# A change to a kernel

A Trainium2 kernel in Tile. Each change is traced through the code before it is run; then its result is given, and at the end why.

## The inputs

From the reference program:

~~~python
D_MODEL = 1024
BATCH = 1
SEQ = 512
DEPTH = 2
N_MIXERS = 4
EPS = 1e-6
Q_BLOCK = 128
D_FF = 4 * D_MODEL
DSA_HEADS = 8
DSA_HEAD_DIM = D_MODEL // DSA_HEADS
IDX_HEADS = 8
IDX_DIM = 64
TOPK_MAX = 256
DSA_IN = 3 * D_MODEL + IDX_HEADS * IDX_DIM + IDX_DIM + IDX_HEADS
CONV_WIDTH = 31
MLA_HEADS = 16
MLA_Q_LORA = 384
MLA_KV_LORA = 256
MLA_NOPE = 64
MLA_ROPE = 32
MLA_V = 64
ROPE_THETA = 10000.0
MLA_IN = MLA_Q_LORA + MLA_KV_LORA + MLA_ROPE
GDN_HEADS = 8
GDN_DK = 128
GDN_DV = 128
GDN_CONV = 4
GDN_CHUNK = 64
GDN_HK = GDN_HEADS * GDN_DK
GDN_HV = GDN_HEADS * GDN_DV
GDN_IN = 2 * GDN_HK + 2 * GDN_HV + 2 * GDN_HEADS
kernel_name = 'hybrid_dsa_conformer_mla_gdn_trunk'
_first_inputs = setup_inputs
_narrow_inputs = setup_inputs
~~~

The reference program's inputs, by name, type and shape:

~~~text
x: float32 [1, 512, 1024]
norm_mix_g: float32 [2, 1024]
norm_mlp_g: float32 [2, 1024]
final_g: float32 [1024]
mlp_w1: float32 [2, 1024, 4096]
mlp_w2: float32 [2, 4096, 1024]
dsa_w_in: float32 [1, 1024, 3656]
dsa_idx_k_g: float32 [1, 64]
dsa_idx_k_b: float32 [1, 64]
dsa_w_out: float32 [1, 1024, 1024]
conv_w_pw1: float32 [1, 1024, 2048]
conv_b_pw1: float32 [1, 2048]
conv_w_dw: float32 [1, 31, 1024]
conv_b_dw: float32 [1, 1024]
conv_ln_g: float32 [1, 1024]
conv_ln_b: float32 [1, 1024]
conv_w_pw2: float32 [1, 1024, 1024]
conv_b_pw2: float32 [1, 1024]
mla_w_in: float32 [0, 1024, 672]
mla_q_norm_g: float32 [0, 384]
mla_w_uq: float32 [0, 384, 1536]
mla_kv_norm_g: float32 [0, 256]
mla_w_ukv: float32 [0, 256, 2048]
mla_w_out: float32 [0, 1024, 1024]
gdn_w_in: float32 [0, 1024, 4112]
gdn_conv_w: float32 [0, 4, 3072]
gdn_a_log: float32 [0, 8]
gdn_dt_bias: float32 [0, 8]
gdn_o_norm_g: float32 [0, 128]
gdn_w_out: float32 [0, 1024, 1024]
~~~

## The kernel

This version passes the check below. Parts that the changes do not touch are left out, as marked.

~~~python
from contextlib import ExitStack
from itertools import islice
import concourse.bass as bass
import concourse.tile as tile
from concourse import mybir
from concourse.masks import make_identity
from concourse._compat import with_exitstack
F32 = mybir.dt.float32
F32R = mybir.dt.float32r
AF = mybir.ActivationFunctionType
OP = mybir.AluOpType
PSUM = bass.MemoryType.PSUM
PE = mybir.EngineType.PE
ACT = mybir.EngineType.Activation
DVE = mybir.EngineType.DVE
P = 128
S = 512
D = 1024
KC = D // P
NB = S // P
DFF = 4096
H = 8
IH = 8
ID = 64
TOPK = 128
TAPS = 31
PAD = TAPS - 1
EPS = 1e-6
NEG = -3.0e38
TAKEN = -3.3e38
CUT = -3.2e38
TAPS0 = ((3, 5), (2, 7), (3, 7), (3, 6), (4, 9), (4, 7), (6, 1), (6, 2))
TAPS1 = {5: (6, 5), 6: (6, 2), 7: (6, 3)}
ASIDE = (0, 6, 7)
WHOLE = 5
ROW = 512
FILL = 64
HS = S // 2
LATE = ((4, 5, 6), (0, 2, 3, 7), (1,))
# ... lines 40 to 47 left out
):
    nc = tc.nc
    small = ctx.enter_context(tc.tile_pool(name="small", bufs=1))
    const = ctx.enter_context(tc.tile_pool(name="const", bufs=1))
    resid = ctx.enter_context(tc.tile_pool(name="resid", bufs=1))
    wraw = ctx.enter_context(tc.tile_pool(name="wraw", bufs=2))
    tmp = ctx.enter_context(tc.tile_pool(name="tmp", bufs=3))
    acc = ctx.enter_context(tc.tile_pool(name="acc", bufs=4, space=PSUM))
    def whole(n):
        return -(-4 * n // ROW) * ROW // 4
    def rows(w):
        return w.rearrange("(k p) c -> p k c", p=P)
    def load(w, k0, kn, c0, cn):
        t = wraw.tile([P, kn, cn], F32, tag="wraw", name="wraw")
        nc.sync.dma_start(t, rows(w)[:, k0:k0 + kn, c0:c0 + cn])
        return t
    wsplit = []
    def split(src, eng=None, pool=None, tag="w", bufs=None):
        a, b = src.shape[1], src.shape[2]
        hi, lo = ((pool or wsplit[-1]).tile([P, whole(a * b)], F32R, tag=tag + x, name=tag + x, bufs=bufs)
                  [:, :a * b].rearrange("p (a b) -> p a b", a=a) for x in ("hi", "lo"))
        nc.scalar.activation(hi, src, AF.Copy)
        (eng or nc.vector).tensor_sub(lo, src, hi.bitcast(F32))
        return hi, lo
    def mm3(ps, wh, wl, xh, xl, start, stop):
        nc.tensor.matmul(ps, wh, xh, start=start, stop=False)
        nc.tensor.matmul(ps, wh, xl, start=False, stop=False)
        nc.tensor.matmul(ps, wl, xh, start=False, stop=stop)
    def table(func, src):
        t = small.tile([P, 8], F32, tag="v", name="table", bufs=3)
        nc.scalar.activation(t[:, 0:1], src[:, 0:1], func)
    def bank(name="mm"):
        return acc.tile([P, S], F32, tag="mm", name=name)
    def proj(w, x2, eng=None, off=0):
        raws, pools = {}, {}
        def unit(j, kh):
            i = (j + off) // 2
            j0, j1 = max(2 * i - off, 0), min(2 * i - off + 2, KC)
            if i not in raws:
                if len(raws) > 1:
                    raws.pop(next(iter(raws)))
                raws[i] = load(w, 0, KC, j0 * P, (j1 - j0) * P)
            return split(raws[i][:, kh * 4:kh * 4 + 4, (j - j0) * P:(j - j0 + 1) * P], eng, pools.get(j),
                         bufs=4 if j in pools else None)
        def block(js, cs=slice(0, S), kept=None, pss=None, ks=range(KC), first=True, last=True):
            kept = {} if kept is None else kept
            pss = pss or [bank() for _ in js]
            for n, k in enumerate(ks):
                kh = k // 4
                for j in js:
                    if (j, kh) not in kept:
                        kept[j, kh] = unit(j, kh)
                xh, xl = x2[k]
                for j, ps in zip(js, pss):
                    hi, lo = kept[j, kh]
                    mm3(ps[:, cs], hi[:, k % 4, :], lo[:, k % 4, :], xh[:, cs], xl[:, cs],
                        first and n == 0, last and n == len(ks) - 1)
            return pss
        block.unit, block.pools = unit, pools
        return block
    ones_d = small.tile([P, FILL // 4], F32, name="ones_d")
    nc.gpsimd.memset(ones_d, 1.0 / D)
    ident = const.tile([P, P], F32, name="ident")
    make_identity(nc, ident)
    ones = const.tile([P, P], F32, name="ones")
    nc.gpsimd.memset(ones, 1.0)
    ones_p = const.tile([P, P], F32, name="ones_p")
    nc.gpsimd.memset(ones_p, 1.0 / P)
    mhalf = small.tile([P, 8], F32, name="mhalf")
    nc.gpsimd.memset(mhalf, -0.5)
    pm0 = small.tile([P, 2 * KC], F32, name="pm0")
    pv = const.tile([P, P], F32, name="pv")
    cw = const.tile([P, 2 * P], F32, name="cw")[:, :KC * TAPS].rearrange("p (c t) -> p c t", t=TAPS)
    hT_all = resid.tile([P, KC, S], F32, name="hT")
    hT = [hT_all[:, c] for c in range(KC)]
    ghi = [resid.tile([P, S], F32R, name=f"ghi{c}") for c in range(KC)]
    glo = [resid.tile([P, S], F32R, name=f"glo{c}") for c in range(KC)]
    g2 = list(zip(ghi, glo))
    vecs = {}
    def vec(name, c=0):
        if name == "mix":
            return pm0[:, c:c + 1]
        return pv[:, vecs[name] + c:vecs[name] + c + 1]
    def scaled(c, g, src=None, cs=slice(0, S)):
        src = hT[c][:, cs] if src is None else src
        nc.scalar.activation(ghi[c][:, cs], src, AF.Copy, scale=g)
        nc.vector.scalar_tensor_tensor(glo[c][:, cs], src, g, ghi[c][:, cs].bitcast(F32),
                                       op0=OP.mult, op1=OP.subtract)
    def inv_root(ps, n, scale, name):
        v = small.tile([P, 8], F32, tag="v", name="v", bufs=3)
        nc.vector.tensor_scalar(v[:, :n], ps, scale, EPS, op0=OP.mult, op1=OP.add)
        r = small.tile([P, 8], F32, tag=name, name=name, bufs=1)
        nc.gpsimd.tensor_tensor(r[:, :n], v[:, :n], mhalf[:, :n], op=OP.pow)
        return r[:, :n]
    def broadcast(cols, n, ps):
        dg = tmp.tile([P, NB, P], F32, tag="sq", name="diag")
        for b in range(n):
            nc.vector.tensor_scalar(dg[:, b, :], ident, cols[:, b:b + 1], None, op0=OP.mult)
            nc.tensor.matmul(ps[:, b * P:(b + 1) * P], ones, dg[:, b, :], start=True, stop=True)
        t = tmp.tile([P, S], F32, tag="rmsb", name="rmsb", bufs=1)
        nc.scalar.activation(t[:, :n * P], ps[:, :n * P], AF.Copy)
        return t
    def rms_start():
        return [tmp.tile([P, S], F32, tag="ss", name="ss", bufs=1), {}]
    def rms_add(st, c, cs=slice(0, S)):
        sq = tmp.tile([P, S], F32, tag="sq", name="sq")
        nc.scalar.activation(sq[:, cs], hT[c][:, cs], AF.Square)
        ss, seen = st
        if cs.start not in seen:
            seen[cs.start] = sq
        elif seen[cs.start] is not None:
            nc.gpsimd.tensor_add(ss[:, cs], seen[cs.start][:, cs], sq[:, cs])
            seen[cs.start] = None
        else:
            nc.gpsimd.tensor_add(ss[:, cs], ss[:, cs], sq[:, cs])
    def rms_cols(st, ps=None):
        ps = ps or bank("rms_ps")
        for b in range(NB):
            nc.tensor.matmul(ps[:, b:b + 1], st[0][:, b * P:(b + 1) * P], ones[:, 0:1], start=True, stop=True)
        return inv_root(ps[:, :NB], NB, 1.0 / D, "rms")
    w_in = dsa_w_in[0]
    with tc.tile_pool(name="wsplit_att", bufs=5) as ws, \
            tc.tile_pool(name="att", bufs=1) as att, \
            tc.tile_pool(name="att_ps", bufs=2, space=PSUM) as att_ps:
        wsplit.append(ws)
        def lg():
            return att_ps.tile([P, S], F32, tag="lg", name="lg")
        def misc():
            return att_ps.tile([P, S], F32, tag="misc", name="misc")
        tri = att.tile([P, P], F32, name="tri")
# ... lines 178 to 181 left out
        ki_h = att.tile([P, S], F32R, name="ki_h")
        ki_l = att.tile([P, S], F32R, name="ki_l")
        wi = small.tile([P, NB, IH], F32, name="wi")
        score = [None] + [att.tile([P, (i + 1) * P], F32, name=f"score{i}") for i in range(1, NB)]
        def ev():
            return att.tile([P, S], F32, tag="ev", name="ev", bufs=3)
        pr = {kind: proj(w_in[:, c0:c0 + D], g2, nc.gpsimd, off=1) for kind, c0 in (("k", D), ("q", 0))}
        def evac2(ps, th, tl, cs=slice(0, S), eng=nc.vector):
            f = ev()[:, cs]
            nc.vector.tensor_mul(f, ps[:, cs], rrow[0][:, cs])
            nc.scalar.activation(th, f, AF.Copy)
            eng.tensor_sub(tl, f, th.bitcast(F32))
        qi, rrow = [], []
        def q_end(j):
            qh = att.tile([P, S - P], F32R, tag="qh", name="qh", bufs=4)
            ql = att.tile([P, S - P], F32R, tag="ql", name="ql", bufs=4)
            evac2(q_ps[j], qh, ql, slice(P, S))
            qi.append((qh, ql))
        vps, v_raw = {}, {}
        def v_parts(half, kb):
            ws = {}
            for k, b in kb:
                if k not in ws:
# ... lines 205 to 210 left out
                    if k == KC - 1:
                        v_raw.clear()
                if b not in vps:
                    vps[b] = bank(f"vps{b}")
                hi, lo = ws[k]
                tb = slice(b * P, (b + 1) * P)
                mm3(vps[b], ghi[k][:, tb], glo[k][:, tb], hi[:, 0, :], lo[:, 0, :], k == 0, k == KC - 1)
                yield
        def v_all(ks):
            return [(k, b) for k in ks for b in range(NB)]
        with tc.tile_pool(name="setup", bufs=1) as setup:
            warm = small.tile([P, 8], F32, name="warm")
            nc.scalar.activation(warm, mhalf, AF.Copy)
            idle = setup.tile([P, 2 * P], F32, name="idle")
            nc.vector.memset(idle, 0.0)
            idle_ps = lg()
            for _ in range(3):
                nc.tensor.matmul(idle_ps[:, :2 * P], idle[:, :P], idle, start=True, stop=True)
            vm = setup.tile([2 * KC, P], F32, name="vm")
            nc.scalar.dma_start(vm, norm_mix_g.rearrange("l (c p) -> (l c) p", p=P))
# ... lines 231 to 233 left out
            for i in range(4):
                xs.append(setup.tile([P, NB, 2 * P], F32, name=f"xs{i}"))
                nc.sync.dma_start(xs[i], xv[:, :, i * 2 * P:(i + 1) * 2 * P])
                t = setup.tile([P, whole(2 * nx)], F32, name=f"xw{i}")
                xw.append(t[:, :2 * nx].rearrange("p (k c) -> p k c", k=2))
                nc.scalar.dma_start(xw[i], rows(w_in)[:, 2 * i:2 * i + 2, 3 * D:])
            vr = setup.tile([P, P], F32, name="vr")
            nc.gpsimd.memset(vr, 0.0)
            n = 0
            for name, a in (("ikg", dsa_idx_k_g), ("ikb", dsa_idx_k_b)):
# ... lines 244 to 253 left out
            cwr = setup.tile([TAPS, D], F32, name="cwr")
# ... lines 255 to 259 left out
            def stream(k):
                hi, lo = split(xw[k // 2][:, k % 2:k % 2 + 1, 2 * P:], nc.gpsimd, setup, "xw", 2)
                hi, lo = hi[:, 0, :], lo[:, 0, :]
                first, last = k == 0, k == KC - 1
                mm3(k_ps[:nkw], hi[:, 2 * P:], lo[:, 2 * P:], ghi[k], glo[k], first, last)
                for j in range(2):
                    js = slice(j * P, (j + 1) * P)
                    mm3(q_ps[j][:, P:], hi[:, js], lo[:, js], ghi[k][:, P:], glo[k][:, P:], first, last)
            for c in range(KC):
                ps = (lg if c == 2 else misc)()
                for b in range(NB):
                    nc.tensor.transpose(ps[:, b * P:(b + 1) * P],
# ... lines 272 to 282 left out
            ssq = small.tile([P, NB, 4], F32, name="ssq")
            for i in range(4):
                for b in range(NB):
                    sq = tmp.tile([P, S], F32, tag="sq", name="sq")
                    nc.scalar.activation(sq[:, :2 * P], xs[i][:, b, :], AF.Square, accum_out=ssq[:, b, i:i + 1])
            ss = small.tile([P, NB], F32, name="ss0")
            nc.vector.reduce_sum(ss, ssq, axis=mybir.AxisListType.X)
            rcol = inv_root(ss, NB, 1.0 / D, "rms")
            rrow.append(broadcast(rcol, NB, misc()))
            pv_ps = misc()
            nc.tensor.transpose(pv_ps[:, :P], vr, ident)
            nc.vector.tensor_copy(pv, pv_ps[:, :P])
            def q_rest(j):
                q_ps.append(lg())
                for k2 in range(0, KC, 2):
                    hi, lo = split(xw[k2 // 2][:, :, (j - 2) * P:(j - 1) * P], None, setup, "xv", 2)
                    for z in range(2):
                        k = k2 + z
                        mm3(q_ps[j][:, P:], hi[:, z, :], lo[:, z, :], ghi[k][:, P:], glo[k][:, P:],
                            k == 0, k == KC - 1)
            q_end(0)
# ... lines 304 to 307 left out
            kt = setup.tile([P, whole(NB * nkw)], F32, name="kt")[:, :NB * nkw].rearrange("p (b d) -> p b d", b=NB)
            nc.vector.tensor_mul(kt, kt_ps, rcol.unsqueeze(2).to_broadcast([P, NB, nkw]))
            mu = small.tile([P, NB], F32, name="mu")
            nc.vector.reduce_sum(mu, kt[:, :, :ID], axis=mybir.AxisListType.X)
            nc.vector.tensor_scalar(mu, mu, 1.0 / ID, None, op0=OP.mult)
            kc = setup.tile([P, NB, ID], F32, name="kc")
            nc.vector.tensor_sub(kc, kt[:, :, :ID], mu.unsqueeze(2).to_broadcast([P, NB, ID]))
            ksq = setup.tile([P, NB, ID], F32, name="ksq")
            nc.vector.tensor_mul(ksq, kc, kc)
            var = small.tile([P, NB], F32, name="var")
            nc.vector.reduce_sum(var, ksq, axis=mybir.AxisListType.X)
            kr = inv_root(var, NB, 1.0 / ID, "kr")
            kn = ev().rearrange("p (b r d) -> p b r d", b=NB, r=2)
            for r in range(2):
                nc.vector.tensor_mul(kn[:, :, r, :], kc, kr.unsqueeze(2).to_broadcast([P, NB, ID]))
            nc.vector.tensor_scalar(wi, kt[:, :, ID:], IH ** -0.5 * ID ** -0.5, None, op0=OP.mult)
            q_rest(2)
            q_rest(3)
# ... lines 326 to 336 left out
            kif = ev()
            nc.vector.tensor_scalar(kif, kn_ps, vec("ikg"), vec("ikb"), op0=OP.mult, op1=OP.add)
            nc.scalar.activation(ki_h, kif, AF.Copy)
            nc.vector.tensor_sub(ki_l, kif, ki_h.bitcast(F32))
# ... lines 341 to 343 left out
        with tc.tile_pool(name="heads", bufs=1) as heads:
            vh, vl, v3 = [], [], []
            def v_end():
# ... lines 347 to 349 left out
                for b in range(NB):
                    if b == NB - 1:
                        f = heads.tile([P, S], F32, tag="v3", name="v3")
# ... lines 353 to 357 left out
                    th = heads.tile([P, S], F32R, tag=f"vh{b}", name="vh")
                    tl = heads.tile([P, S], F32R, tag=f"vl{b}", name="vl")
# ... lines 360 to 364 left out
            def slot(kind, h, part):
                return heads.tile([P, S], F32R, tag=f"{kind}{h % 4}{part}", name=f"{kind}{part}")
            def qk_block(kind, h):
                th, tl = slot(kind, h, "h"), slot(kind, h, "l")
                evac2(pr[kind]([h])[0], th, tl, eng=nc.gpsimd)
                qk[kind, h] = th, tl
            with tc.tile_pool(name="idx", bufs=2) as idx:
                def scores(j):
                    qh, ql = qi[j]
                    for i in range(1, NB):
# ... lines 375 to 380 left out
                        for r, sp in enumerate(sps):
                            h = (2 * j + r + IH // 2) % IH
                            w = wi[:, i, h:h + 1]
                            if j + r == 0:
                                nc.vector.tensor_scalar(score[i], sp[:, :n], 0.0, w, op0=OP.max, op1=OP.mult)
                            else:
                                rl = idx.tile([P, S], F32, tag="rl", name="rl", bufs=2)
                                nc.scalar.activation(rl[:, :n], sp[:, :n], AF.Relu)
                                nc.vector.scalar_tensor_tensor(score[i], rl[:, :n], w, score[i],
                                                               op0=OP.mult, op1=OP.add)
                            yield
                def topk(rounds):
                    for _ in rounds:
                        m8s = []
                        for i in range(1, NB):
                            m8s.append(small.tile([P, 8], F32, tag=f"m8{i}", name="m8", bufs=2))
                            nc.vector.max(m8s[-1], score[i])
                        for i in range(1, NB):
                            nc.vector.match_replace(score[i], m8s[i - 1], score[i], TAKEN)
                with tc.manual_schedule(engines={PE}):
                    between = islice(v0, 13)
                    for j in range(IH // 2):
                        for _ in scores(j):
                            next(between, None)
                    for i in range(1, NB):
                        nc.vector.tensor_add(score[i][:, i * P:], score[i][:, i * P:], tri)
# ... lines 407 to 416 left out
                for i in range(1, NB):
                    nc.vector.tensor_scalar(score[i], score[i], CUT, NEG, op0=OP.is_gt, op1=OP.mult)
                bias = [tri] + score[1:]
            with tc.tile_pool(name="att_p", bufs=2) as att_p:
                probs, oT = {}, {}
                def soft(h):
                    kh, kl = qk["k", h]
                    qh, ql = qk["q", h]
                    nm = small.tile([P, NB], F32, tag="nm", name="nm", bufs=2)
                    sm = small.tile([P, NB], F32, tag="sm", name="sm", bufs=2)
                    pm = []
                    for i in range(NB):
# ... lines 429 to 431 left out
                        nw = max(n, 2 * P)
                        mm3(lp[:, :nw], qh[:, q], ql[:, q], kh[:, :nw], kl[:, :nw], True, True)
                        pt = att_p.tile([P, n], F32, tag=f"p{i}", name="p")
                        nc.vector.tensor_tensor_reduce(pt, lp[:, :n], bias[i], op0=OP.add, op1=OP.min,
                                                       scale=-(P ** -0.5), scalar=3.0e38, accum_out=nm[:, i:i + 1])
                        nc.scalar.activation(pt, pt, AF.Exp, bias=nm[:, i:i + 1], scale=-1.0,
                                             accum_out=sm[:, i:i + 1])
                        pm.append(pt)
                    rs = small.tile([P, NB], F32, tag="rs", name="rs", bufs=2)
                    nc.vector.reciprocal(rs, sm)
                    for i in range(NB):
                        nc.vector.tensor_scalar(pm[i], pm[i], rs[:, i:i + 1], None, op0=OP.mult)
                    probs[h] = pm
                def apply(h):
# ... lines 446 to 448 left out
                    for j in range(NB):
# ... lines 450 to 453 left out
                        if j < NB - 1:
                            th = att_p.tile([P, n], F32R, tag=f"pth{j}", name="pth", bufs=1)
                            tl = att_p.tile([P, n], F32R, tag=f"ptl{j}", name="ptl", bufs=1)
                            nc.scalar.activation(th, tp[:, :n], AF.Copy)
                            nc.vector.tensor_sub(tl, tp[:, :n], th.bitcast(F32))
                            mm3(op[:, j * P:], vh[j][:, hc], vl[j][:, hc], th, tl, j == 0, False)
                        else:
                            tf = att_p.tile([P, n], F32, tag="ptf", name="ptf", bufs=1)
                            nc.scalar.activation(tf, tp[:, :n], AF.Copy)
                            nc.tensor.matmul(op[:, j * P:], v3[0][:, hc], tf, start=False, stop=True)
                    if h < 4:
                        th = heads.tile([P, S], F32R, name=f"oh{h}")
                        tl = heads.tile([P, S], F32R, name=f"ol{h}")
                    else:
                        th, tl = slot("q", h, "h"), slot("q", h, "l")
                    nc.scalar.activation(th, op, AF.Copy)
# ... lines 470 to 472 left out
                def wo(j, ks):
                    for k in ks:
                        kh = k // 4
                        if kh not in wo_raw:
                            wo_raw[kh] = load(dsa_w_out[0], kh * 4, 4, 0, S)
                        if j not in wo_ps:
                            wo_ps[j] = bank()
                        if (j, kh) not in wo_units:
                            wo_units[j, kh] = split(wo_raw[kh][:, :, j * P:(j + 1) * P], nc.gpsimd)
                        hi, lo = wo_units[j, kh]
                        mm3(wo_ps[j], hi[:, k % 4, :], lo[:, k % 4, :], *oT[k], k == 0, k == KC - 1)
                soft(0)
                soft(1)
# ... lines 486 to 520 left out
                def wo_end(c, ps):
                    nc.vector.tensor_add(hT[c], ps, hT[c])
                    scaled(c, vec("mlp", c))
                    rms_add(st, c)
# ... lines 525 to 530 left out
    def strassen(pool, y, first_xs, v, u, dbank, rr):
        xs = [[t[:, 2 * i:2 * i + 2] for i in range(4)] for t in first_xs]
        xs += [[pool.tile([P, 5, HS], F32R, name=f"x{part}{i}") for i in range(4)] for part in "hl"]
        xop, vs = {}, {}
        for i in range(4):
            for z, name in enumerate(("b11", "d1")):
                xop[name, i] = xs[0][i][:, z], xs[1][i][:, z]
            for z, name in enumerate(("b21", "b22", "e2", "e3", "e4")):
                xop[name, i] = xs[2][i][:, z], xs[3][i][:, z]
        def parts(src, hi, lo):
            nc.scalar.activation(hi, src, AF.Copy)
            nc.vector.tensor_sub(lo, src, hi.bitcast(F32))
        def hidden(j, ps):
            i = j // 2
            r = tmp.tile([P, S], F32, tag="sq", name="hr")
            nc.vector.scalar_tensor_tensor(r, ps, 0.0, rr[0], op0=OP.max, op1=OP.mult)
            r = r.rearrange("p (h t) -> p h t", h=2)
            if j % 2 == 0:
                vi = vs[i] = v(i)
                nc.scalar.activation(vi[:, 0:3:2], r, AF.Square)
                nc.vector.tensor_sub(vi[:, 1], vi[:, 0], vi[:, 2])
                parts(vi[:, :2], xs[0][i], xs[1][i])
            else:
                vi, ui = vs[i], u(i)
                nc.scalar.activation(ui[:, :2], r, AF.Square)
                nc.vector.scalar_tensor_tensor(ui[:, 2], ui[:, 1], -1.0, vi[:, 1], op0=OP.mult, op1=OP.subtract)
                nc.vector.tensor_sub(ui[:, 3], ui[:, 1], vi[:, 2])
                nc.vector.scalar_tensor_tensor(ui[:, 4], ui[:, 2], -1.0, ui[:, 0], op0=OP.mult, op1=OP.subtract)
                parts(ui, xs[2][i], xs[3][i])
        def down(w, fresh=False, complete=lambda t, half: None, amid=lambda: None):
            def raw(r, k, tag=None):
                t = (pool if tag else wraw).tile([P, 4, S], F32, tag=tag or "wraw", name="wraw", bufs=2)
                nc.sync.dma_start(t, rows(w)[:, k:KC:2, r * S:(r + 1) * S])
                return t
            a = {"a11": raw(0, 0), "a21": raw(1, 0), "a22": raw(1, 1, "wd")}
            banks, seen = {}, set()
            def product(bk, wn, xn, start):
                for k in range(4):
                    if wn == "a22" and k == 2:
                        amid()
                    hi, lo = split(a[wn][:, k:k + 1, :])
                    xh, xl = xop[xn, k]
                    for z in range(2):
                        if (bk, z) not in banks:
                            banks[bk, z] = bank(bk) if bk == "al" else dbank(bk)
                        zs = slice(z * P, (z + 1) * P)
                        for n, (l, m) in enumerate(((xh, hi), (xl, hi), (xh, lo))):
                            nc.tensor.matmul(banks[bk, z], l[:, zs], m[:, 0, :], start=start and k == n == 0,
                                             stop=k == 3 and n == 2, skip_group_check=not start)
            def to(bk, t, half, sign):
                for z in range(2):
                    o = y[2 * t + z][:, half * S:(half + 1) * S]
                    if fresh and (t, half) not in seen:
                        nc.scalar.activation(o, banks[bk, z], AF.Copy, scale=float(sign))
                    else:
                        (nc.vector.tensor_add if sign > 0 else nc.vector.tensor_sub)(o, o, banks[bk, z])
                seen.add((t, half))
            product("al", "a11", "b11", True)
            to("al", 0, 0, 1)
            s = a["s"] = pool.tile([P, 4, S], F32, tag="wd", name="ws", bufs=2)
            nc.vector.tensor_add(s, a["a21"], a["a22"])
            product("ga", "s", "d1", True)
            to("ga", 1, 1, -1)
            nc.vector.tensor_add(s, s, a["a11"])
            nc.vector.tensor_add(a["a21"], a["a21"], a["a11"])
            a["a12"] = raw(0, 1)
            product("al", "s", "e2", False)
            to("al", 1, 0, 1)
            product("be", "a12", "b21", True)
            to("be", 0, 0, 1)
            complete(0, 0)
            product("al", "a21", "e3", False)
            to("al", 1, 1, -1)
            complete(1, 1)
            nc.vector.tensor_add(s, s, a["a12"])
            product("ga", "s", "b22", False)
            to("ga", 1, 0, 1)
            complete(1, 0)
            product("al", "a22", "e4", False)
            to("al", 0, 1, -1)
            complete(0, 1)
        return hidden, down
    NG = DFF // D
    aproj, gproj = (proj(conv_w_pw1[0][:, i * D:(i + 1) * D], g2, off=1) for i in range(2))
    pw1, pw1_kept = [], ({}, {})
    def pw1_first(k):
        for i, p in enumerate((aproj, gproj)):
            if k == 0:
                pw1_kept[i].update(((0, kh), p.unit(0, kh)) for kh in range(2))
            ps = p([0], kept=pw1_kept[i], pss=pw1[i:i + 1], ks=(k,), first=k == 0, last=k == KC - 1)
            if k == 0:
                pw1.extend(ps)
    wsplit.append(ctx.enter_context(tc.tile_pool(name="wsplit_mid", bufs=8)))
    conv_ctx = ExitStack()
    late = conv_ctx.enter_context(tc.tile_pool(name="late", bufs=1))
    diags = {}
    def stacked_taps():
        for i, cc in enumerate(LATE):
            ns = [max(TAPS0[c][0], TAPS1.get(c, (0, 0))[0]) for c in cc]
            t = late.tile([P, sum(ns), 4, 32], F32, tag=f"late{i}", name=f"diag{i}")
            for c, n in zip(cc, ns):
                diags[c] = t[:, :n]
                t = t[:, n:]
        t = tmp.tile([P, S], F32, tag="sq", name="cw4")
        cw4, sel = t[:, :2 * P], t[:, 2 * P:2 * P + 32]
        nc.gpsimd.tensor_add(sel, ident[:, 0:32], ident[:, 32:64])
        for z in (2, 3):
            nc.gpsimd.tensor_add(sel, sel, ident[:, z * 32:(z + 1) * 32])
        ps = bank("cw4_ps")
        for i in range(2):
            r = tmp.tile([P, S], F32, tag="sq", name="cwr")[:, :P].rearrange("p (s i) -> p s i", s=4)
            if i:
                nc.gpsimd.memset(r, 0.0)
            for a in range(4 - i):
                t = 16 * i + 4 * a
                nc.sync.dma_start(r[a * 32:(a + 1) * 32],
                                  conv_w_dw[0][t:t + 4].rearrange("s (g i) -> g s i", i=32))
            nc.tensor.transpose(ps[:, i * P:(i + 1) * P], r.rearrange("p s i -> p (s i)"), ident)
        nc.vector.tensor_copy(cw4, ps[:, :2 * P])
        for c in range(KC):
            for a in range(diags[c].shape[1]):
                k0 = a * 32 + 4 * c
                nc.gpsimd.tensor_mul(diags[c][:, a], sel.unsqueeze(1).to_broadcast([P, 4, 32]),
                                     cw4[:, k0:k0 + 4].unsqueeze(2).to_broadcast([P, 4, 32]))
    with tc.tile_pool(name="m1", bufs=1) as m1, \
            tc.tile_pool(name="m1_ps", bufs=4, space=PSUM) as m1_ps:
        def d1bank(name):
            return m1_ps.tile([P, S], F32, tag="dn", name=name)
        y1 = [m1.tile([P, D], F32, name=f"y1{b}") for b in range(NB)]
        rr = []
        hidden1, down1 = strassen(m1, y1,
                                  [late.tile([P, 8, HS], F32R, tag=f"late{z}", name=f"x{z}") for z in range(2)],
                                  lambda i: m1.tile([P, 3, HS], F32, tag="v", name="v"),
                                  lambda i: m1.tile([P, 5, HS], F32, tag="u", name="u"), d1bank, rr)
        def turned(c):
            ps = d1bank("yt")
            for b in range(NB):
                nc.tensor.transpose(ps[:, b * P:(b + 1) * P], y1[b][:, c * P:(c + 1) * P], ident)
            nc.vector.tensor_add(hT[c], ps, hT[c])
            scaled(c, vec("mix", KC + c))
            rms_add(st, c)
        def all_turned(cc):
            for c in cc:
                turned(c)
        def taps_made(t, half):
            if t == half == 0:
                stacked_taps()
        with tc.manual_schedule(engines={PE}):
            for g in range(NG):
                up, first = proj(mlp_w1[0][:, g * D:(g + 1) * D], g2), []
                if g == 0:
                    first += up([0])
                    cols = rms_cols(st)
                    first += up([1])
                    rr.append(broadcast(cols, NB, bank("bc")))
                for j in range(KC):
                    hidden1(j, first[j] if j < len(first) else up([j])[0])
                w2 = mlp_w2[0][g * D:(g + 1) * D, :]
                if g < NG - 1:
                    down1(w2, g == 0)
            st = rms_start()
            down1(w2, False, taps_made, lambda: all_turned(range(4)))
            for k in range(4):
                pw1_first(k)
            all_turned(range(4, KC))
            aps = aproj([1], kept=pw1_kept[0], ks=range(4), last=False)
            for k in range(4, KC):
                pw1_first(k)
            ps = bank("rms_ps")
            cols = rms_cols(st, ps)
            aproj([1], kept=pw1_kept[0], pss=aps, ks=range(4, KC), first=False)
            rr = [broadcast(cols, NB, ps)]
            table(AF.Sigmoid, ghi[KC - 1].bitcast(F32))
    halves = [slice(0, HS), slice(HS, S)]
    with tc.tile_pool(name="cv", bufs=1) as cv, \
            tc.tile_pool(name="dram", bufs=1, space=bass.MemoryType.DRAM) as dram, \
            tc.tile_pool(name="cv_ps", bufs=2, space=PSUM) as cv_ps:
        us = [cv.tile([P, PAD + S], F32, name=f"u{c}") for c in range(KC)]
        for u in us:
            nc.gpsimd.memset(u[:, :PAD], 0.0)
        vs = [u[:, :S] for u in us]
        with tc.tile_pool(name="cv_t", bufs=2) as cv_t:
            def cbank():
                return cv_ps.tile([P, S], F32, tag="conv", name="pw2")
            def gated(c, aps, gps, cs=slice(0, S)):
                tg = cv_t.tile([P, S], F32, tag="tg", name="tg")[:, cs]
                nc.vector.tensor_mul(tg, gps[:, cs], rr[0][:, cs])
                nc.scalar.activation(tg, tg, AF.Sigmoid, bias=vec("bpw1", KC + c))
                ta = cv_t.tile([P, S], F32, tag="ta", name="ta", bufs=1)[:, cs]
                nc.vector.tensor_mul(ta, aps[:, cs], rr[0][:, cs])
                nc.vector.scalar_tensor_tensor(us[c][:, PAD + cs.start:PAD + cs.stop], ta, vec("bpw1", c), tg,
                                               op0=OP.add, op1=OP.mult)
            pilot = cv.tile([P, S], F32, name="pilot")
            def taps(c, cs, npe, npool):
# ... lines 725 to 728 left out
                def sh(t, more=0):
                    return u[:, cs.start + t:cs.stop + t + more]
                def wt(t):
                    return cw[:, c, t:t + 1]
                w = n + 4 * (npe - 1)
                flat = dram.tile([P, w + 3], F32, name=f"flat{c}_{cs.start}")
                nc.sync.dma_start(flat, sh(0, w + 3 - n))
                sh4 = cv_t.tile([P, 4, S + 4 * (TAPS // 4 - 1)], F32, tag="sh4", name="sh4")
# ... lines 737 to 739 left out
                cps = cv_ps.tile([P, S], F32, tag="conv", name="conv")[:, :n]
# ... lines 741 to 744 left out
                pa = cv_t.tile([P, S], F32, tag="pa", name="pa", bufs=5)[:, :n]
                for t in range(p0, d0):
                    pt = pa if t == p0 else cv_t.tile([P, S], F32, tag="pt", name="pt", bufs=4)[:, :n]
                    if t == p0:
                        nc.scalar.activation(pt, sh(t), AF.Identity, bias=vec("bdw", c), scale=wt(t))
                    else:
                        nc.scalar.activation(pt, sh(t), AF.Copy, scale=wt(t))
                    if t > p0:
                        nc.gpsimd.tensor_add(pa, pa, pt)
                if c:
                    if npool:
                        nc.gpsimd.tensor_add(pa, pa, pilot[:, cs])
                    else:
                        nc.scalar.activation(pa, pilot[:, cs], AF.Identity, bias=vec("bdw", c))
                if c in ASIDE:
                    for t in range(d0, TAPS):
                        nc.vector.scalar_tensor_tensor(pa, sh(t), wt(t), pa, op0=OP.mult, op1=OP.add)
                    nc.vector.tensor_add(v, cps, pa)
                else:
                    for t in range(d0, TAPS - 1):
                        nc.vector.scalar_tensor_tensor(cps, sh(t), wt(t), cps, op0=OP.mult, op1=OP.add)
                    nc.vector.tensor_add(cps, cps, pa)
                    nc.vector.scalar_tensor_tensor(v, sh(TAPS - 1), wt(TAPS - 1), cps, op0=OP.mult, op1=OP.add)
            cols_ps = cv_ps.tile([P, S], F32, name="cols", bufs=1)[:, :2 * NB].rearrange("p (i b) -> p i b", i=2)
            run = [cv.tile([P, S], F32, name=f"run{i}") for i in range(2)]
            def stat(c, cs):
                v = vs[c][:, cs]
                if c == 0:
                    ps = cv_ps.tile([P, S], F32, name="pilot_ps", bufs=1)
                    nc.tensor.matmul(ps, ones_p, v, start=True, stop=True)
                    nc.scalar.activation(pilot, ps, AF.Copy, scale=-1.0)
                    nc.vector.tensor_add(v, v, pilot)
                sq = tmp.tile([P, S], F32, tag="sq", name="sq")[:, cs] if c else run[1]
                nc.scalar.activation(sq, v, AF.Square)
                for i, t in enumerate((v, sq)):
                    r = run[i][:, cs]
                    if c:
                        nc.gpsimd.tensor_add(r, vs[0][:, cs] if c == 1 and i == 0 else r, t)
                    if c == KC - 1:
                        for b in range((cs.stop - cs.start) // P):
                            nc.tensor.matmul(cols_ps[:, i, cs.start // P + b:cs.start // P + b + 1],
                                             r[:, b * P:(b + 1) * P], ones_d[:, 0:1], start=True, stop=True)
            def norm_scales(cs, between=lambda: None):
                b0, nb = cs.start // P, HS // P
                st = small.tile([P, 2, nb], F32, tag="st", name="st", bufs=2)
                nc.vector.tensor_copy(st, cols_ps[:, :, b0:b0 + nb])
                d2 = small.tile([P, nb], F32, tag="d2", name="d2", bufs=2)
                nc.vector.tensor_mul(d2, st[:, 0], st[:, 0])
                nc.vector.tensor_sub(d2, st[:, 1], d2)
                lr = inv_root(d2, nb, 1.0, "lr")
                between()
                ps = bank("lnb")
                dg = tmp.tile([P, NB, P], F32, tag="sq", name="diag")
                for i, t in enumerate((st[:, 0], lr)):
                    for b in range(nb):
                        nc.vector.tensor_scalar(dg[:, i * nb + b, :], ident, t[:, b:b + 1], None, op0=OP.mult)
                        nc.tensor.matmul(ps[:, (i * nb + b) * P:(i * nb + b + 1) * P], ones, dg[:, i * nb + b, :],
                                         start=True, stop=True)
                dr = cv_t.tile([P, S], F32, tag="ta", name="dr", bufs=1)
                nc.scalar.activation(dr, ps, AF.Copy)
# ... lines 805 to 818 left out
            def first(c):
                cs = slice(0, S) if c < WHOLE else halves[0]
                taps(c, cs, *TAPS0[c])
                stat(c, cs)
# ... lines 823 to 825 left out
            def pw1_half(c, cs):
                gated(c, *(p([c], cs, k)[0] for p, k in zip((aproj, gproj), halved)), cs)
            for c in range(KC):
                if c < WHOLE:
                    gated(c, *(pw1 if c == 0 else (aps if c == 1 else aproj([c])) + gproj([c])))
                else:
                    pw1_half(c, halves[0])
                if c:
# ... lines 834 to 841 left out
            def second(c):
                taps(c, halves[1], *TAPS1[c])
                stat(c, halves[1])
# ... lines 845 to 847 left out
            def pw2_end(j, ps, cs):
                nc.vector.scalar_tensor_tensor(hT[j][:, cs], ps, vec("bpw2", j), hT[j][:, cs],
                                               op0=OP.add, op1=OP.add)
                rms_add(st, j, cs)
            def pw2_run(js, cs, kept, banks=(bank, bank, bank, bank)):
                pss = pw2(js, cs, kept, [f() for f in banks[:len(js)]])
                for j, ps in zip(js, pss):
                    pw2_end(j, ps[:, cs], cs)
            kept = {}
            pw2_run((0, 1, 2, 3), halves[0], kept)
            for j in range(4, KC):
                for c in {4: (5, 6), 5: (7,)}.get(j, ()):
                    second(c)
                if j < 6:
                    kept.clear()
                pw2_run((j,), halves[0], kept)
            def scaled_first(cc):
                for c in cc:
                    scaled(c, vec("mlp", KC + c), cs=halves[0])
            with tc.manual_schedule(engines={DVE}):
                dr = norm_scales(halves[1], lambda: scaled_first((0, 1)))
                scaled_first(range(2, KC))
            up = proj(mlp_w1[1][:, :D], g2)
# ... lines 871 to 873 left out
            norm(halves[1], dr)
            pw2_run((4, 5, 6, 7), halves[1], kept, (bank, cbank, bank, cbank))
            kept.clear()
            pw2_run((0, 1), halves[1], kept)
            pw2_run((2, 3), halves[1], kept, (cbank, cbank))
            for c in (4, 5, 6, 7, 0, 1, 2, 3):
                scaled(c, vec("mlp", KC + c), cs=halves[1])
            for j in range(2):
                up([j], halves[1], ukept, ahead[j:j + 1], (4, 5, 6, 7, 0, 1, 2, 3))
    conv_ctx.close()
    with tc.tile_pool(name="m2", bufs=1) as m2, \
            tc.tile_pool(name="m2_ps", bufs=4, space=PSUM) as m2_ps:
        y = [m2.tile([P, D], F32, name=f"y{b}") for b in range(NB)]
        fg = m2.tile([P, D], F32, name="fg")
        nc.scalar.dma_start(fg, final_g.rearrange("(o d) -> o d", o=1).to_broadcast([P, D]))
        ysq = small.tile([P, NB, 2], F32, name="ysq")
        fo = {}
        def dbank(name):
            return m2_ps.tile([P, S], F32, tag="dn", name=name)
        for b in range(NB):
            for half in range(2):
                ps = dbank("rt")
                for z in range(4):
                    c = 4 * half + z
                    nc.tensor.transpose(ps[:, z * P:(z + 1) * P], hT[c][:, b * P:(b + 1) * P], ident)
                nc.scalar.activation(y[b][:, half * S:(half + 1) * S], ps, AF.Copy)
        def squares(b, half):
            hs = slice(half * S, (half + 1) * S)
            sq = tmp.tile([P, S], F32, tag="sq", name="sq")
            nc.scalar.activation(sq, y[b][:, hs], AF.Square, accum_out=ysq[:, b, half:half + 1])
            o = y[b][:, hs]
            nc.vector.tensor_mul(o, o, fg[:, hs])
            fo[b, half] = o
        def finish(b):
            s1 = small.tile([P, 1], F32, tag="fs", name="fs", bufs=2)
            nc.vector.tensor_add(s1, ysq[:, b, 0:1], ysq[:, b, 1:2])
            r1 = inv_root(s1, 1, 1.0 / D, f"fr{b}")
            for half, eng in ((0, nc.sync), (1, nc.scalar)):
                o = fo[b, half]
                if half:
                    nc.vector.tensor_scalar(o, o, r1, None, op0=OP.mult)
                else:
                    nc.scalar.activation(o, o, AF.Copy, scale=r1)
                eng.dma_start(out[0, b * P:(b + 1) * P, half * S:(half + 1) * S], o)
        def complete(t, half):
            for z in range(2):
                squares(2 * t + z, half)
            if (t, half) in ((1, 0), (0, 1)):
                for z in range(2):
                    finish(2 * t + z)
        free = hT_all.rearrange("p c (h t) -> p (c h) t", h=2)
        rr = []
        hidden, down = strassen(m2, y, [m2.tile([P, 8, HS], F32R, name=f"x{part}") for part in "hl"],
                                lambda i: free[:, 8 * (i % 2):8 * (i % 2) + 3],
                                lambda i: free[:, 8 * (i % 2) + 3:8 * (i % 2) + 8], dbank, rr)
        with tc.manual_schedule(engines={PE}):
            rr.append(broadcast(rms_cols(st), NB, bank("bc")))
            for g in range(NG):
                if g:
                    up, ahead = proj(mlp_w1[1][:, g * D:(g + 1) * D], g2), []
                for j in range(KC):
                    hidden(j, ahead[j] if j < len(ahead) else up([j])[0])
                down(mlp_w2[1][g * D:(g + 1) * D, :], False, *([complete] if g == NG - 1 else []))
_INS = ['x', 'norm_mix_g', 'norm_mlp_g', 'final_g', 'mlp_w1', 'mlp_w2',
        'dsa_w_in', 'dsa_idx_k_g', 'dsa_idx_k_b', 'dsa_w_out',
        'conv_w_pw1', 'conv_b_pw1', 'conv_w_dw', 'conv_b_dw', 'conv_ln_g', 'conv_ln_b', 'conv_w_pw2', 'conv_b_pw2']
def kernel(**inputs):
    import numpy as _np
    import concourse.bacc as _bacc
    from concourse.bass_utils import run_bass_kernel_spmd as _run
    nc = _bacc.Bacc("TRN2", target_bir_lowering=False, num_devices=1)
    arrays, args = {}, []
    for name in _INS:
        a = _np.ascontiguousarray(inputs[name])
        arrays[f"in_{name}_dram"] = a
        args.append(nc.dram_tensor(f"in_{name}_dram", a.shape, mybir.dt.from_np(a.dtype), kind="ExternalInput").ap())
    args.append(nc.dram_tensor("out_0_dram", (1, S, D), F32, kind="ExternalOutput").ap())
    with tile.TileContext(nc, schedule_with_timeline_sim=True) as tc:
        kernel_body(tc, *args)
    r = _run(nc, [arrays], core_ids=[0])
    return r.results[0]["out_0_dram"]
~~~

## The check

Each version is built for the chip and then run in the instruction-level simulator with its race detector on. The run must end, and the outputs must be finite and agree with the reference within bounds. A version can fail by a data race, a semaphore race, a deadlock, NaN or inf, wrong values, a read of memory that it has not written, or a refusal by the build. The simulator fills memory that was never written with NaN and refuses most reads of bytes that still belong to an earlier tile. Tile gives a tile its slot at its first write; tiles of one tag take their slots in the order in which the code first writes them, while other ready work may be reordered; a deadlock over slots is found when the kernel is built.

## Change 1, to the kernel above

~~~diff
--- before.py
+++ after.py
@@ -557,28 +557,34 @@
                 nc.vector.tensor_sub(ui[:, 3], ui[:, 1], vi[:, 2])
                 nc.vector.scalar_tensor_tensor(ui[:, 4], ui[:, 2], -1.0, ui[:, 0], op0=OP.mult, op1=OP.subtract)
                 parts(ui, xs[2][i], xs[3][i])
-        def down(w, fresh=False, complete=lambda t, half: None, amid=lambda: None):
+        def down(w, fresh=False, complete=lambda t, half, zs: None, amid=lambda: None,
+                 apart=False):
             def raw(r, k, tag=None):
                 t = (pool if tag else wraw).tile([P, 4, S], F32, tag=tag or "wraw", name="wraw", bufs=2)
                 nc.sync.dma_start(t, rows(w)[:, k:KC:2, r * S:(r + 1) * S])
                 return t
             a = {"a11": raw(0, 0), "a21": raw(1, 0), "a22": raw(1, 1, "wd")}
             banks, seen = {}, set()
-            def product(bk, wn, xn, start):
+            def product(bk, wn, xn, start, zz=range(2), kept=None):
                 for k in range(4):
                     if wn == "a22" and k == 2:
                         amid()
-                    hi, lo = split(a[wn][:, k:k + 1, :])
+                    if kept is None or k not in kept:
+                        hi, lo = split(a[wn][:, k:k + 1, :])
+                        if kept is not None:
+                            kept[k] = hi, lo
+                    else:
+                        hi, lo = kept[k]
                     xh, xl = xop[xn, k]
-                    for z in range(2):
+                    for z in zz:
                         if (bk, z) not in banks:
                             banks[bk, z] = bank(bk) if bk == "al" else dbank(bk)
                         zs = slice(z * P, (z + 1) * P)
                         for n, (l, m) in enumerate(((xh, hi), (xl, hi), (xh, lo))):
                             nc.tensor.matmul(banks[bk, z], l[:, zs], m[:, 0, :], start=start and k == n == 0,
                                              stop=k == 3 and n == 2, skip_group_check=not start)
-            def to(bk, t, half, sign):
-                for z in range(2):
+            def to(bk, t, half, sign, zz=range(2)):
+                for z in zz:
                     o = y[2 * t + z][:, half * S:(half + 1) * S]
                     if fresh and (t, half) not in seen:
                         nc.scalar.activation(o, banks[bk, z], AF.Copy, scale=float(sign))
@@ -598,17 +604,19 @@
             to("al", 1, 0, 1)
             product("be", "a12", "b21", True)
             to("be", 0, 0, 1)
-            complete(0, 0)
+            complete(0, 0, range(2))
             product("al", "a21", "e3", False)
             to("al", 1, 1, -1)
-            complete(1, 1)
+            complete(1, 1, range(2))
             nc.vector.tensor_add(s, s, a["a12"])
             product("ga", "s", "b22", False)
             to("ga", 1, 0, 1)
-            complete(1, 0)
-            product("al", "a22", "e4", False)
-            to("al", 0, 1, -1)
-            complete(0, 1)
+            complete(1, 0, range(2))
+            kept = {}
+            for zz in ((0,), (1,)) if apart else (range(2),):
+                product("al", "a22", "e4", False, zz, kept)
+                to("al", 0, 1, -1, zz)
+                complete(0, 1, zz)
         return hidden, down
     NG = DFF // D
     aproj, gproj = (proj(conv_w_pw1[0][:, i * D:(i + 1) * D], g2, off=1) for i in range(2))
@@ -672,7 +680,7 @@
         def all_turned(cc):
             for c in cc:
                 turned(c)
-        def taps_made(t, half):
+        def taps_made(t, half, zz):
             if t == half == 0:
                 stacked_taps()
         with tc.manual_schedule(engines={PE}):
@@ -887,7 +895,7 @@
         fg = m2.tile([P, D], F32, name="fg")
         nc.scalar.dma_start(fg, final_g.rearrange("(o d) -> o d", o=1).to_broadcast([P, D]))
         ysq = small.tile([P, NB, 2], F32, name="ysq")
-        fo = {}
+        fo, ms = {}, {}
         def dbank(name):
             return m2_ps.tile([P, S], F32, tag="dn", name=name)
         for b in range(NB):
@@ -902,12 +910,14 @@
             sq = tmp.tile([P, S], F32, tag="sq", name="sq")
             nc.scalar.activation(sq, y[b][:, hs], AF.Square, accum_out=ysq[:, b, half:half + 1])
             o = y[b][:, hs]
+            q = ysq[:, b, half:half + 1]
+            nc.vector.tensor_scalar(q, q, 1.0 / D, ms.get(b, EPS), op0=OP.mult, op1=OP.add)
+            ms[b] = q
             nc.vector.tensor_mul(o, o, fg[:, hs])
             fo[b, half] = o
         def finish(b):
-            s1 = small.tile([P, 1], F32, tag="fs", name="fs", bufs=2)
-            nc.vector.tensor_add(s1, ysq[:, b, 0:1], ysq[:, b, 1:2])
-            r1 = inv_root(s1, 1, 1.0 / D, f"fr{b}")
+            r1 = small.tile([P, 1], F32, tag=f"fr{b}", name="fr", bufs=1)
+            nc.gpsimd.tensor_tensor(r1, ms[b], mhalf[:, :1], op=OP.pow)
             for half, eng in ((0, nc.sync), (1, nc.scalar)):
                 o = fo[b, half]
                 if half:
@@ -915,11 +925,11 @@
                 else:
                     nc.scalar.activation(o, o, AF.Copy, scale=r1)
                 eng.dma_start(out[0, b * P:(b + 1) * P, half * S:(half + 1) * S], o)
-        def complete(t, half):
-            for z in range(2):
+        def complete(t, half, zz):
+            for z in zz:
                 squares(2 * t + z, half)
             if (t, half) in ((1, 0), (0, 1)):
-                for z in range(2):
+                for z in zz:
                     finish(2 * t + z)
         free = hT_all.rearrange("p c (h t) -> p (c h) t", h=2)
         rr = []
@@ -933,7 +943,7 @@
                     up, ahead = proj(mlp_w1[1][:, g * D:(g + 1) * D], g2), []
                 for j in range(KC):
                     hidden(j, ahead[j] if j < len(ahead) else up([j])[0])
-                down(mlp_w2[1][g * D:(g + 1) * D, :], False, *([complete] if g == NG - 1 else []))
+                down(mlp_w2[1][g * D:(g + 1) * D, :], False, **(dict(complete=complete, apart=True) if g == NG - 1 else {}))
 _INS = ['x', 'norm_mix_g', 'norm_mlp_g', 'final_g', 'mlp_w1', 'mlp_w2',
         'dsa_w_in', 'dsa_idx_k_g', 'dsa_idx_k_b', 'dsa_w_out',
         'conv_w_pw1', 'conv_b_pw1', 'conv_w_dw', 'conv_b_dw', 'conv_ln_g', 'conv_ln_b', 'conv_w_pw2', 'conv_b_pw2']
~~~

### Trace

1. The hunks in order.
- `down` gains `apart`; its `complete` callback takes a third argument.
- `product` gains `zz` and `kept`: it caches the `split` results (tags `whi`, `wlo` of `wsplit[-1]`) and loops z over `zz`. PSUM `banks[bk, z]` are touched.
- `to` gains `zz`; it writes `y[2*t+z]`.
- The first three `complete` calls pass `range(2)`. The last product, "al" with a22 and e4, runs once per `zz` with a shared `kept`.
- `taps_made` takes `zz`.
- `ms = {}` is added.
- `squares` adds a VectorE `tensor_scalar` in place on a `ysq` column.
- `finish` drops `s1` and `inv_root`; a GpSimd pow writes `r1`, tag `fr{b}`, shape [P,1].
- The m2 `complete` loops over `zz`.
- The last m2 `down` passes `complete=complete, apart=True`.

2. Do the callers match the new signatures? `down1(w2, g == 0)` and the m2 `down` for g = 0..2 use the default lambda, which now has three parameters. `down1(w2, False, taps_made, lambda: all_turned(range(4)))` binds `complete` and `amid` by position, and their positions are unchanged. All four `complete` calls pass three positional arguments. The name `zs` against `zz` is immaterial.

3. The non-apart path. The loop is `for zz in ((0,), (1,)) if apart else (range(2),)`, which gives one trip with `zz = range(2)`. `kept` starts empty, so each k in 0..3 calls `split` once and stores the result. `amid()` fires once, at k == 2. Other `product` calls have `kept=None` and split as before. The instruction stream of m1, and of m2 for g < 3, is unchanged; the dict only holds Python references.

4. The apart path (m2, g = 3): is `amid` run twice? It is called at k == 2 in both trips. The m2 call passes only `complete` and `apart`, so `amid` is `lambda: None` and emits nothing.

5. Slots of `whi`/`wlo`: can keeping four units deadlock? In m2, `wsplit[-1]` is `wsplit_mid`, with `bufs=8`. `split` passes `bufs=None`, so the pool's 8 applies, as far as the printed lines show.
- Trip z=0: k = 0, 1, 2, 3 each write one `whi` and one `wlo` tile, [P, 512] F32R, from `a["a22"][:, k:k+1, :]`.
- Trip z=1: no new split; all four pairs are read again.
- The peak held is 4 of 8 per tag.
- Earlier holders are the splits of `product("ga", "s", "b22")` and before, all read by matmuls earlier in PE order. `ukept` units were last read in the `up([j], halves[1], ukept, ...)` loop before m2.
- Between the two trips, `to` and `complete` allocate no tile of these tags, and no split follows.
The fourth pair therefore waits only on matmuls that precede it. The tile shape is unchanged, so the pool does not grow.

6. Is the source of the split still valid? `a["a22"] = raw(1, 1, "wd")` is never modified in place; only `s` and `a["a21"]` are. It is read four times by `split` in trip z=0, and then the `wd` slot is free. Trip z=1 reads only hi/lo, written under those names in trip z=0.

7. PSUM accumulation with the z trips separated. `banks["al", 0]` and `banks["al", 1]` are two [P, 512] F32 tiles of tag `mm`: 2 KiB each, one full bank each.
- `start=start and k == n == 0` is true only in `product("al", "a11", "b11", True)`, once per z. The final product has `start=False`.
- The Trainium skill, PSUM — Partial Sum Buffer, states that a first matmul clears written-bits only for its own bank. It also states that a matmul without the flag adds where the bit is set, and that VectorE accesses leave the bits alone.
- Both banks had all 512 columns written on 128 partitions, and both stay live from the first product to the last `to`. No other start lands in them.
- Per bank the order of the 12 matmuls (k = 0..3, n = 0..2) is as before, with `stop` at k == 3, n == 2.
- In trip z=0, VectorE `tensor_sub(o, o, banks["al", 0])` reads bank al0 while PE writes al1, a different bank, so there is no collision. The read of al0 depends on its writers through the tile, which Tile tracks.
The sums match the old ones.

8. PE order under `manual_schedule(engines={PE})`. `complete(0, 1, (0,))` emits ScalarE, VectorE, GpSimd and DMA work only. Trip z=1's matmuls need `xop["e4", k]`, the kept pairs and al1, all produced earlier. Nothing in `complete` waits on a later matmul: the `sq` tile (bufs=3) has one writer, the Square, and frees at once. No cycle forms.

9. The `ms` chain by hand. The calls at g = 3 come in this order:
- `complete(0,0)`: b = 0, 1, half 0. `ms.get(b, EPS)` gives EPS, so `ysq[:,b,0] = s0/1024 + 1e-6` and `ms[b]` is that column.
- `complete(1,1)`: b = 2, 3, half 1. Again EPS; `ysq[:,b,1] = s1/1024 + 1e-6`.
- `complete(1,0)`: b = 2, 3, half 0. `ysq[:,b,0] = s0/1024 + ysq[:,b,1]`, then `finish(2)`, `finish(3)`.
- `complete(0,1,(0,))`: b = 0, half 1. `s1/1024 + ysq[:,0,0]`, then `finish(0)`.
- `complete(0,1,(1,))`: the same for b = 1.
The argument `ms.get` is evaluated before `ms[b] = q`, so the second call sees the first column. Each `finish` reads `(s0+s1)/1024 + EPS`, with EPS added once. The old path computed `(s0+s1) * (1/D) + EPS`, then pow −0.5. Scaling by 1/1024 is exact, so the two differ only by fp32 rounding.

10. Who writes `q` before it is read? The line above, `activation(..., accum_out=ysq[:, b, half:half + 1])`, on ScalarE, on the same slice. Each of the 8 columns is accumulated once and scaled once. The Square reads `y[b][:, hs]` before `tensor_mul(o, o, fg[:, hs])` overwrites it, and that order in the code is kept. Its input is final at that point, since `to("al", 0, 1, -1, zz)` for the same z precedes it.

11. Legality of the new `tensor_scalar`. Input and output are [128,1] fp32 in SBUF, in place at the same address. The first form has two immediates. The second has an immediate `1.0 / D` and a [P,1] fp32 pointer. The Trainium skill, DVE: scalar operands, raw-bit mode, write accounting and state across instructions, states that an immediate is fp32 whatever the other scalar's dtype. It requires a shared dtype only between two pointer scalars. Input and pointer both start at partition 0, so the quadrants agree. The pointer column was written by an earlier VectorE instruction; the Trainium skill, VectorE: DVE Perf Modes, warns that such a read by the very next VectorE instruction is stale without a semaphore. Both accesses are slices of the tile `ysq`, outside any critical section, so Tile emits the wait.

12. The new `finish`. `nc.gpsimd.tensor_tensor(r1, ms[b], mhalf[:, :1], op=OP.pow)` has three [128,1] SBUF operands and no PSUM. `mhalf` was set to −0.5 at the start. The base is at least 1e-6, so the result is finite. Tags `fr0..fr3` have one tile each with bufs=1; they shrink from [P,8] to [P,1]. The removed block used `fs` and a `v` tile; it carried only the dependency from `ysq` to `r1`, which now runs through `ms[b]`. `r1` feeds the VectorE scalar and the ScalarE `scale`, both after its write.

13. Output coverage. `finish` runs for b = 2, 3, 0, 1, each storing both halves from `fo[b, 0]` and `fo[b, 1]`, which are set by then. All 512 rows by 1024 columns are written once.

14. Weighing. No changed code lies in the left-out parts, and no fault follows from the printed lines. The riskiest new access is trip z=1 rereading the four kept `whi`/`wlo` pairs, closed by `tile_pool(name="wsplit_mid", bufs=8)` against a need of 4. Next is the mixed immediate and pointer `tensor_scalar`, where a builder refusal is the residual risk. The forecast is that the version passes.

Verdict before the run: it passes the check (chance of passing: 90 in 100).

### Result

The version passed the check. It also gave the right result on a Trainium2 chip.

## Why change 1 passed

A near version read memory that it had not written, or went out of bounds:

~~~text
RuntimeError: Attempt to read data for sbuf tensor y11_2803 (id: 548) accessed memory that's potentially conflicting with
  - vh_2174 (line 358, id: 441)
~~~

From that version to this one:

~~~diff
--- before.py
+++ after.py
@@ -558,5 +558,6 @@
                 nc.vector.scalar_tensor_tensor(ui[:, 4], ui[:, 2], -1.0, ui[:, 0], op0=OP.mult, op1=OP.subtract)
                 parts(ui, xs[2][i], xs[3][i])
-        def down(w, fresh=False, complete=lambda t, half, zs: None, amid=None):
+        def down(w, fresh=False, complete=lambda t, half, zs: None, amid=lambda: None,
+                 apart=False):
             def raw(r, k, tag=None):
                 t = (pool if tag else wraw).tile([P, 4, S], F32, tag=tag or "wraw", name="wraw", bufs=2)
@@ -567,5 +568,5 @@
             def product(bk, wn, xn, start, zz=range(2), kept=None):
                 for k in range(4):
-                    if wn == "a22" and k == 2 and amid:
+                    if wn == "a22" and k == 2:
                         amid()
                     if kept is None or k not in kept:
@@ -613,5 +614,5 @@
             complete(1, 0, range(2))
             kept = {}
-            for zz in (range(2),) if amid else ((0,), (1,)):
+            for zz in ((0,), (1,)) if apart else (range(2),):
                 product("al", "a22", "e4", False, zz, kept)
                 to("al", 0, 1, -1, zz)
@@ -943,5 +944,5 @@
                 for j in range(KC):
                     hidden(j, ahead[j] if j < len(ahead) else up([j])[0])
-                down(mlp_w2[1][g * D:(g + 1) * D, :], False, *([complete] if g == NG - 1 else []))
+                down(mlp_w2[1][g * D:(g + 1) * D, :], False, **(dict(complete=complete, apart=True) if g == NG - 1 else {}))
 _INS = ['x', 'norm_mix_g', 'norm_mlp_g', 'final_g', 'mlp_w1', 'mlp_w2',
         'dsa_w_in', 'dsa_idx_k_g', 'dsa_idx_k_b', 'dsa_w_out',
~~~

The weak place is the first-write test in `to`: `if fresh and (t, half) not in seen` copies, anything else reads `o`, and `seen.add((t, half))` has no z in its key. Key (0, 1) is first met in the last product. The rule, from the code: under `fresh`, the first `to` of a key must cover both z in one call.

The near version chose `(range(2),) if amid else ((0,), (1,))`, so it also split `down1(w2, g == 0)`, where `fresh` is true. Trip z=0 copied into `y1[0][:, 512:1024]` and marked (0, 1) seen. Trip z=1 then took `tensor_sub(o, o, ...)` on `y1[1][:, 512:1024]`, which nothing had written. The message names `y11_2803`, that is `f"y1{b}"` with b = 1, whose bytes still belonged to `vh_2174`. It does not name the instruction, but in the printed code this `tensor_sub` is the only read of `y1[1]` that comes before a write of the same bytes: columns 0 to 511 were copied by the first `to`, and `turned` reads later. On a chip it would subtract from stale data (not run).

This version keeps the same `to`. It is protected by `((0,), (1,)) if apart else (range(2),)`, the default `apart=False`, and `apart=True` passed only in the last m2 call. There `fresh` is `False` and all of `y` was written from the `rt` transposes.

The trace in hindsight. The forecast was right, but the trace never tested `seen` against the split trips and ranked the kept `whi`/`wlo` pairs as the top risk. Step 3 decided it: m1 keeps one trip with `range(2)`, so the `fresh` call is unchanged. No step said that the split call has `fresh` false or who first wrote `y`.

Step 7 is false in "is true only in `product("al", "a11", "b11", True)`": three products pass `True`; "ga" and "be" do too, into `dbank` banks, so the conclusion stands.

Step 5's claim on `ukept` rested on the printed loop; the lines that make and first fill `ukept` are left out. The result settles the doubts on the immediate-plus-pointer `tensor_scalar` and on 4 of 8 slots.

To carry over. When one loop over output tiles is split into separate calls, check that a first-write flag such as `seen` is keyed as finely as the new trips, and list every caller that reaches the split path with `fresh` true.
